# A change to a kernel

A Trainium2 kernel in Tile. Each change is traced through the code before it is run; then its result is given, and at the end why.

## The inputs

From the reference program:

~~~python
D_MODEL = 1024
BATCH = 1
SEQ = 256
DEPTH = 1
MEM_LEN = 256
POOL_WIDTH = D_MODEL // 2
POOL_WINDOWS = (2, 4, 8, 16)
POOL_GROUP = POOL_WIDTH // len(POOL_WINDOWS)
ATTN_WIDTH = D_MODEL - POOL_WIDTH
ATTN_HEAD_DIM = 64
ATTN_HEADS = ATTN_WIDTH // ATTN_HEAD_DIM
IN_WIDTH = POOL_WIDTH + 3 * ATTN_WIDTH
MOBA_BLOCK = 256
MOBA_TOPK = 3
Q_CHUNK = 16
XATTN_HEADS = 4
XATTN_HEAD_DIM = D_MODEL // XATTN_HEADS
D_FF = -(-8 * D_MODEL // (3 * 256)) * 256
DEEPNORM_ALPHA = (2.0 * DEPTH) ** 0.25
DEEPNORM_BETA = (8.0 * DEPTH) ** -0.25
LN_EPS = 1e-5
kernel_name = "hymba_pool_moba_deepnorm_layer"
_drawn_inputs = setup_inputs
def setup_inputs(seed: int = 0) -> dict:
    key = jax.random.key(seed)
    ks = jax.random.split(key, 20)
    f32 = jnp.float32
    nrm = lambda k, shape, s: jax.random.normal(k, shape, f32) * s
    L, D = DEPTH, D_MODEL
    return {
        "x": nrm(ks[0], (BATCH, SEQ, D), 1.0),
        "mem": nrm(ks[1], (BATCH, MEM_LEN, D), 1.0),
        "w_in": nrm(ks[2], (L, D, IN_WIDTH), D ** -0.5),
        "w_pool": nrm(ks[3], (L, len(POOL_WINDOWS), POOL_GROUP, POOL_GROUP), POOL_GROUP ** -0.5),
        "pool_scale": 1.0 + nrm(ks[4], (L, POOL_WIDTH), 0.02),
        "w_out": nrm(ks[5], (L, D, D), D ** -0.5 * DEEPNORM_BETA),
        "ln1_g": 1.0 + nrm(ks[6], (L, D), 0.02),
        "ln1_b": nrm(ks[7], (L, D), 0.02),
        "w_xq": nrm(ks[8], (L, D, D), D ** -0.5),
        "w_xkv": nrm(ks[9], (L, D, 2 * D), D ** -0.5),
        "w_xo": nrm(ks[10], (L, D, D), D ** -0.5 * DEEPNORM_BETA),
        "ln2_g": 1.0 + nrm(ks[11], (L, D), 0.02),
        "ln2_b": nrm(ks[12], (L, D), 0.02),
        "w_gate": nrm(ks[13], (L, D, D_FF), D ** -0.5),
        "w_up": nrm(ks[14], (L, D, D_FF), D ** -0.5),
        "w_down": nrm(ks[15], (L, D_FF, D), D_FF ** -0.5 * DEEPNORM_BETA),
        "ln3_g": 1.0 + nrm(ks[16], (L, D), 0.02),
        "ln3_b": nrm(ks[17], (L, D), 0.02),
    }
def setup_inputs(seed=0):
    import zlib
    import numpy as np
    out = dict(_drawn_inputs(seed))
    spreads = {}
    factors = {'pool_scale': 8.0,
     'ln1_b': 2.761,
     'ln2_g': 2.728,
     'ln2_b': 2.769,
     'ln3_g': 2.861,
     'ln3_b': 2.874}
    for name, (base, spread) in spreads.items():
        noise = np.random.default_rng([zlib.crc32(name.encode()), seed]).standard_normal(out[name].shape)
        drawn = base * np.exp(spread * noise) if base else spread * noise
        out[name] = __import__('jax').numpy.asarray(drawn.astype(out[name].dtype))
    for name, factor in factors.items():
        out[name] = (out[name] * factor).astype(out[name].dtype)
    return out
~~~

## The kernel

This version passes the check below.

~~~python
from contextlib import ExitStack
import concourse.bass as bass
import concourse.tile as tile
from concourse import mybir
from concourse.masks import make_identity
from concourse._compat import with_exitstack
F32 = mybir.dt.float32
F32R = mybir.dt.float32r
AF = mybir.ActivationFunctionType
OP = mybir.AluOpType
AX = mybir.AxisListType
P = 128
D = 1024
S = 256
T = S // P
KD = D // P
CW = 256
HD = 64
XH = 4
DFF = 2816
FB = DFF // P
NFC = DFF // CW
WINDOWS = (2, 4, 8, 16)
PADW = 16
ALPHA = 2.0 ** 0.25
EPS = 1e-5
NEG = -3.0e38
RAW_BUFS, W_BUFS, LATE_BUFS = 7, 8, 1
A8_BUFS = 11
PR_BUFS = 6
BUSY = 7
MIXED = (2, 0)
SINGLE = (2, 3, 6, 7)
DOWN = (1, 2, 3, 4, 5, 6, 7, 8, 10, 0, 9)
SUMMED = DOWN[:-2]
LAST = DOWN[-2:]
ALL = slice(None)
CUT = 640
def r32(t):
    return t.bitcast(F32)
class Stream:
    def __init__(self, nc, raw_pool, pool):
        self.nc, self.raw_pool, self.pool = nc, raw_pool, pool
        self.fourth, self.held_raw = {}, {}
        self.src, self.raws, self.tiles, self.homes = [], [], [], []
        self.loads, self.splits = {}, {}
        self.used, self.held = 0, True
        self.pace, self.asked = 1, 0
        self.cuts, self.casts = {}, {}
        self.late, self.ahead = None, W_BUFS
    def add(self, src, parts=2):
        n = src.shape[1] // parts
        first = len(self.src)
        self.src += [src[:, i * n:(i + 1) * n, :] for i in range(parts)]
        return range(first, len(self.src))
    def add_fourth(self, src, of):
        number = len(self.src)
        self.src.append(src)
        self.fourth[number] = of
        self.held_raw[of] = number
        return number
    def before(self, number, load):
        self.loads.setdefault(number, []).append(load)
    def before_split(self, number, split):
        self.splits.setdefault(number, []).append(split)
    def fetch(self, upto, queue):
        while len(self.raws) < min(upto, len(self.src)):
            i = len(self.raws)
            for load in self.loads.pop(i, []):
                load()
            src = self.src[i]
            if i < len(self.homes):
                raw = self.homes[i]
            else:
                raw = self.raw_pool.tile(self.shape(i), F32, tag="raw", name=f"w{i}r")
            if i in self.fourth:
                queue.dma_start(raw[:, 1:2, :], src)
            else:
                for s, q in self.cuts.get(i, [(slice(None), queue)]):
                    q.dma_start(raw[:, :, s], src[:, :, s])
            self.raws.append(raw)
    def shape(self, i):
        if i in self.fourth:
            i = self.fourth[i]
        return list(self.src[i].shape)
    def widen(self, pool):
        self.late, self.ahead = (len(self.tiles), pool), W_BUFS + LATE_BUFS + 1
    def fetch_ahead(self):
        while len(self.raws) < len(self.src):
            i, done = len(self.raws), len(self.tiles)
            waiting = [j for j in range(len(self.homes), i)
                       if self.held_raw.get(j, j) >= done]
            if len(waiting) >= RAW_BUFS:
                break
            self.fetch(i + 1, self.nc.sync)
    def prepare(self, upto, eng=None):
        nc = self.nc
        while len(self.tiles) < min(upto, len(self.src)):
            i = len(self.tiles)
            src = self.src[i]
            for split in self.splits.pop(i, []):
                split()
            self.fetch(i + 1, nc.sync)
            raw = self.raws[i]
            shape = self.shape(i)
            pool = self.pool
            tags = [{"tag": "hi"}, {"tag": "lo"}]
            if self.late and (i - self.late[0]) % self.ahead < LATE_BUFS:
                pool = self.late[1]
            elif self.late and (i - self.late[0]) % self.ahead == LATE_BUFS:
                pool, tags = self.spare, [{"tag": "pair", "bufs": 3}] * 2
            hi = pool.tile(shape, F32R, name=f"w{i}h", **tags[0])
            lo = pool.tile(shape, F32R, name=f"w{i}l", **tags[1])
            for group in self.casts.get(i, [[slice(None)]]):
                for s in group:
                    nc.scalar.copy(hi[:, :, s], raw[:, :, s])
                if i + 1 in self.fourth:
                    self.fetch(i + 2, nc.sync)
                    nxt = self.raws[i + 1]
                    nc.vector.tensor_add(nxt[:, 0], self.raws[self.fourth[i + 1]][:, 0], nxt[:, 1])
                s = slice(group[0].start, group[-1].stop)
                (eng or nc.vector).tensor_sub(lo[:, :, s], raw[:, :, s], r32(hi[:, :, s]))
            self.tiles.append((hi, lo))
            self.fetch_ahead()
    def next(self):
        if not self.held:
            self.prepare(min(self.used + self.ahead, len(self.tiles) + 1))
    def get(self, numbers, k):
        n = self.src[numbers[0]].shape[1]
        self.prepare(numbers[k // n] + 1)
        self.asked += 1
        if not self.held and self.asked % self.pace == 0:
            self.prepare(min(self.used + self.ahead, len(self.tiles) + 1))
        return self.parts_of(numbers, k)
    def parts_of(self, numbers, k):
        n = self.src[numbers[0]].shape[1]
        hi, lo = self.tiles[numbers[k // n]]
        return hi[:, k % n, :], lo[:, k % n, :]
    def rows(self, numbers):
        return sum(self.src[i].shape[1] for i in numbers)
    def done(self, numbers, k):
        n = self.src[numbers[0]].shape[1]
        if k % n == n - 1:
            self.used += 1
@with_exitstack
def decoder_layer(
    ctx: ExitStack, tc: tile.TileContext, x, x_t, mem_t, w_qkv, w_u, w_pool, w_out,
    w_mix, ln1_g, ln1_b, w_xq, w_xk, w_xkv, w_xo, ln2_g, ln2_b, w_gu, w_down, w_sum, ln3_g, ln3_b, out,
):
    nc = tc.nc
    cp = ctx.enter_context(tc.tile_pool(name="const", bufs=1))
    dram = ctx.enter_context(tc.tile_pool(name="dram", bufs=1, space=bass.MemoryType.DRAM))
    rp = ctx.enter_context(tc.tile_pool(name="raw", bufs=RAW_BUFS, side="right"))
    wp = ctx.enter_context(tc.tile_pool(name="weights", bufs=W_BUFS))
    ap = ctx.enter_context(tc.tile_pool(name="acts", bufs=A8_BUFS))
    sp = ctx.enter_context(tc.tile_pool(name="small", bufs=3))
    pa = ctx.enter_context(tc.tile_pool(name="pacc", bufs=4, space=bass.MemoryType.PSUM))
    pb = ctx.enter_context(tc.tile_pool(name="pmisc", bufs=4, space=bass.MemoryType.PSUM))
    ctx.enter_context(tc.manual_schedule())
    early = ctx.enter_context(ExitStack())
    ep = early.enter_context(tc.tile_pool(name="early", bufs=1))
    def a8(name, dt=F32):
        return ap.tile([P, KD, S], dt, tag="a8", name=name)
    def bank(name):
        return pb.tile([P, 512], F32, tag="b", name=name)
    def accbank(name):
        return pa.tile([P, 512], F32, tag="acc", name=name)
    ws = Stream(nc, rp, wp)
    ws.spare = sp
    def cols(w, c):
        return ws.add(w[c])
    def rows(w, k0, c0, nk=1, width=D):
        return ws.add(w[k0 * P:(k0 + nk) * P, c0:c0 + width].rearrange("(k p) n -> p k n", p=P), 1)
    def block(w, at, shape):
        j, n = shape
        return w[at:at + P * j * n].rearrange("(p j n) -> p j n", p=P, j=j)
    c_qk = []
    for k in range(KD):
        if k < 3:
            first = [ws.add(block(w_qkv, (2 * k + j) * P * 512, (1, 512)), 1)[0] for j in range(2)]
            c_qk.append(range(first[0], first[1] + 1))
        else:
            c_qk.append(ws.add(block(w_qkv, k * P * 1024, (2, 512)), 1))
    c_v = [ws.add(block(w_qkv, (KD + i) * P * 1024, (2, 512)), 1) for i in range(KD // 2)]
    ws.cuts[0] = [(slice(0, 256), nc.scalar), (slice(256, 512), nc.scalar)]
    ws.casts[0] = [[slice(0, 128), slice(128, 256)], [slice(256, 512)]]
    c_u = [cols(w_u, c) for c in range(2)]
    c_xk = [cols(w_xk, c) for c in range(4)]
    mix_z = dram.tile([P, 2, len(MIXED), 512], F32, name="mix_z")
    mix_w = dram.tile([P, len(MIXED), 512], F32, name="mix_w")
    c_mix = [{}, {}]
    for j in range(len(MIXED)):
        c_mix[j]["y"] = ws.add(w_mix[:, 0:2, j, :], 1)[0]
        c_mix[j]["z"] = ws.add(mix_z[:, :, j, :], 1)[0]
    c_mix[0]["o"] = ws.add(w_mix[:, 3, :, :], 1)[0]
    for j in range(len(MIXED)):
        c_mix[j]["w"] = ws.add_fourth(mix_w[:, j:j + 1, :], c_mix[j]["y"])
    c_one = [rows(w_out, k, 0) for k in SINGLE]
    c_xv = [rows(w_xkv, k, D) for k in range(KD)]
    c_xq = [cols(w_xq, c) for c in range(4)]
    c_xo = [rows(w_xo, k, 0) for k in range(KD)]
    c_gu = [ws.add(w_gu[c], 4) for c in range(NFC)]
    sum_z = dram.tile([P, 2, len(SUMMED), 512], F32, name="sum_z")
    sum_w = dram.tile([P, len(SUMMED), 512], F32, name="sum_w")
    c_dn = {}
    for j, c in enumerate(SUMMED):
        add = {"y": lambda: ws.add(w_sum[:, 0:2, j, :], 1)[0],
               "o": lambda: ws.add(w_sum[:, 3, j:min(j + 2, len(SUMMED)), :], 1)[0],
               "w": lambda: ws.add_fourth(sum_w[:, j:j + 1, :], c_dn[c]["y"]),
               "z": lambda: ws.add(sum_z[:, :, j, :], 1)[0]}
        c_dn[c] = {}
        for what in "ozyw" if c == SUMMED[-1] else "yowz" if j % 2 == 0 else "ywz":
            c_dn[c][what] = add[what]()
    for c in LAST:
        c_dn[c] = [ws.add(w_down[k * P:(k + 1) * P, :].rearrange("(k p) n -> p k n", p=P), 1)[0]
                   for k in (2 * c, 2 * c + 1)]
    xt = ap.tile([P, T, D], F32, tag="a8", name="xt")
    class Both:
        def __init__(self, name):
            self.tiles = [ap.tile([P, KD // 2, 2, S], F32R, tag="a8", name=f"{name}{i}") for i in range(2)]
        def parts(self, k, n, ts=ALL):
            t, j = self.tiles[k // 4], k % 4
            return t[:, j:j + n, 0, ts], t[:, j:j + n, 1, ts]
        def pair(self, k, ts=ALL):
            t, j = self.tiles[k // 4], k % 4
            return t[:, j, 0, ts], t[:, j, 1, ts]
        def both(self, k):
            return self.tiles[k // 4][:, k % 4].rearrange("p a s -> p (a s)")
    xT, mT = Both("xT"), Both("mT")
    def load_x():
        nc.sync.dma_start(xt, x.rearrange("(t p) d -> p t d", p=P))
    xr = a8("xr")
    home = [ap.tile([P, 4, 512], F32, tag="a8", name=f"wr{i}") for i in range(2)]
    ws.homes = [home[0][:, n:n + 1, :] for n in range(4)]
    ws.homes += [home[1][:, 0:1, :], home[1][:, 1:2, :], home[1][:, 2:4, :]]
    def load_xt(k, n=2):
        nc.sync.dma_start(xr[:, k:k + n, :], block(x_t, k * P * S, (n, S)))
    def split_xt(k, n=2):
        split(*xT.parts(k, n), xr[:, k:k + n, :])
    mr = []
    def load_mem():
        mr.append(a8("mr"))
        nc.sync.dma_start(mr[0], mem_t)
    def split_mem(k):
        split(*mT.parts(k, 4), mr[0][:, k:k + 4, :])
    pool_w = ep.tile([P, 4 * P + 4], F32, name="pool_w")
    psc = pool_w[:, 4 * P:]
    def load_pool():
        nc.sync.dma_start(pool_w, w_pool)
    gb, gbs = {}, {}
    def load_norm(tag, i, v):
        def load():
            if i not in gbs:
                gbs[i] = ap.tile([P, 2, D], F32, tag="a8", name=f"gb{i}")
            gb[tag, i] = gbs[i][:, "gb".index(tag), :]
            nc.sync.dma_start(gb[tag, i], v[None, :].to_broadcast([P, D]))
        return load
    ws.before(c_v[3][0], load_mem)
    ws.before(c_xk[1][0], load_pool)
    ws.before(c_mix[0]["y"], load_x)
    def begin_mix():
        nc.sync.dma_start(mix_z, w_mix[:, 1:3])
        nc.sync.dma_start(mix_w, w_mix[:, 1])
    ws.before(c_xk[1][1], begin_mix)
    ws.before(c_xq[2][0], load_norm("g", 2, ln2_g))
    ws.before(c_xo[0][0], load_norm("b", 2, ln2_b))
    ws.before(c_dn[5]["y"], load_norm("g", 3, ln3_g))
    ws.before(c_dn[5]["w"], load_norm("b", 3, ln3_b))
    THIRD = len(SUMMED) // 3
    def begin_sums(i):
        js = slice(i * THIRD, (i + 1) * THIRD)
        nc.sync.dma_start(sum_z[:, :, js], w_sum[:, 1:3, js])
    def begin_second(i):
        js = slice(i * THIRD, (i + 1) * THIRD)
        nc.sync.dma_start(sum_w[:, js], w_sum[:, 1, js])
    for i, c in enumerate((1, 2, 8)):
        ws.before(c_gu[c][0], lambda i=i: begin_sums(i))
        ws.before(c_gu[c][2], lambda i=i: begin_second(i))
    def add_to(dst, src):
        nc.gpsimd.dma_start(dst, src, accum_op=OP.add, max_dma_last_dim=8192)
    def add_quarters(i):
        js = slice(i * THIRD, (i + 1) * THIRD)
        add_to(sum_z[:, :, js], w_sum[:, 2:4, js])
        add_to(sum_w[:, js], sum_z[:, 1, js])
    ident = cp.tile([P, P], F32, name="ident")
    make_identity(nc, ident)
    ident_r = cp.tile([P, P], F32R, name="ident_r")
    nc.vector.tensor_copy(ident_r, ident)
    tri = ep.tile([P, S], F32, name="tri")
    nc.gpsimd.memset(tri, 0.0)
    nc.gpsimd.affine_select(
        out=tri[:, P:], in_=tri[:, P:], compare_op=OP.is_ge, fill=NEG, base=0,
        pattern=[[-1, P]], channel_multiplier=1,
    )
    cnt = ep.tile([P, PADW], F32, name="cnt")
    nc.gpsimd.iota(cnt, pattern=[[1, PADW]], base=1, channel_multiplier=0,
                   allow_small_or_imprecise_dtypes=True)
    mhalf = cp.tile([P, 96], F32, name="mhalf")[:, 0:1]
    nc.vector.memset(mhalf, -0.5)
    upad = ep.tile([P, 4, PADW + S], F32, name="upad")
    nc.vector.memset(upad[:, :, :PADW], 0.0)
    fac = ep.tile([P, 4, PADW], F32, name="fac")
    def three(ps, w, y, start, stop, part=False):
        (wa, wb), (ya, yb) = w, y
        nc.tensor.matmul(ps, wa, ya, start=start, stop=False, skip_group_check=part)
        nc.tensor.matmul(ps, wa, yb, start=False, stop=False, skip_group_check=part)
        nc.tensor.matmul(ps, wb, ya, start=False, stop=stop, skip_group_check=part)
    def pair(hl, *ix):
        return hl[0][ix], hl[1][ix]
    def proj_both(pss, numbers, yT, group=KD):
        for k0 in range(0, KD, group):
            for k in range(k0, k0 + group):
                hi, _ = ws.get(numbers, k)
                for b, ps in enumerate(pss):
                    nc.tensor.matmul(ps, hi[:, b * P:(b + 1) * P], yT.both(k), start=k == 0, stop=False,
                                     skip_group_check=True)
                yield
            for k in range(k0, k0 + group):
                _, lo = ws.parts_of(numbers, k)
                for b, ps in enumerate(pss):
                    nc.tensor.matmul(ps[:, S:], lo[:, b * P:(b + 1) * P], yT.pair(k)[0], start=False,
                                     stop=k == KD - 1, skip_group_check=True)
                ws.done(numbers, k)
                if ws.pace == 1:
                    ws.next()
                yield
    def proj_n(pss, numbers, yT, last=True):
        for k in range(KD):
            for t, ps in pss.items():
                three(ps, yT.pair(k, slice(t * P, (t + 1) * P)), ws.get(numbers, k), k == 0, k == KD - 1)
            if last:
                ws.done(numbers, k)
            yield
    def proj_rows(acc, chunks, get, pieces, first, last, free, again=False):
        last_k = sum(ws.rows(numbers) for numbers in chunks) - 1
        k0 = 0
        for numbers in chunks:
            nk = ws.rows(numbers)
            for t in sorted({piece[0] for piece in pieces}):
                for j in range(nk):
                    k = k0 + j
                    y = pair(get(k), ALL, slice(t * P, (t + 1) * P))
                    hi, lo = ws.get(numbers, j)
                    for piece in pieces:
                        if piece[0] == t:
                            s = slice(*piece[1:])
                            three(acc[piece], y, (hi[:, s], lo[:, s]), first and k == 0, last and k == last_k,
                                  again)
                    if free and t == pieces[-1][0]:
                        ws.done(numbers, j)
                    yield
            k0 += nk
    def run(gen, n=None):
        while n is None or n > 0:
            if next(gen, gen) is gen:
                return False
            n = None if n is None else n - 1
        return True
    def split(h, l, ps):
        nc.scalar.copy(h, ps)
        nc.vector.tensor_sub(l, ps, r32(h))
    def split_scaled(h, l, ps, scale):
        nc.scalar.mul(h, ps, scale)
        nc.vector.scalar_tensor_tensor(l, ps, scale, r32(h), op0=OP.mult, op1=OP.subtract)
    def transpose_tok(dst, tok, t, k0):
        ps = bank("tp")
        for k in range(4):
            nc.tensor.transpose(ps[:, k * P:(k + 1) * P], tok[:, (k0 + k) * P:(k0 + k + 1) * P], ident)
        ts = slice(t * P, (t + 1) * P)
        split(*dst.parts(k0, 4, ts), ps.rearrange("p (k t) -> p k t", k=4))
    qkT = a8("qkT")
    qT, kT = qkT[:, 0:4, :], qkT[:, 4:8, :]
    def keep_busy(n):
        ps = bank("busy")
        spark = nc.const_aps.tensor(0.0, [P, P], F32)
        for _ in range(n):
            nc.tensor.matmul(ps[:, :P], spark, spark, start=True, stop=True)
    qk = [(accbank if i < 4 else bank)(f"pqk{i}") for i in range(8)]
    def keep_qk(i):
        dst, ps = qkT[:, i, :], qk[i]
        if i < 4:
            nc.scalar.mul(dst, ps[:, S:], HD ** -0.5)
            nc.vector.scalar_tensor_tensor(dst, ps[:, :S], HD ** -0.5, dst, op0=OP.mult, op1=OP.add)
        else:
            nc.scalar.copy(dst, ps[:, S:])
            nc.vector.tensor_add(dst, ps[:, :S], dst)
    def product_qk(k):
        x_hi, x_lo = xT.pair(k)
        first, last = k == 0, k == KD - 1
        def part(i):
            hl = ws.parts_of(c_qk[k], i // 4)
            return [w[:, i % 4 * P:(i % 4 + 1) * P] for w in hl]
        def high(i):
            nc.tensor.matmul(qk[i], part(i)[0], xT.both(k), start=first, stop=False, skip_group_check=True)
        def low(i):
            nc.tensor.matmul(qk[i][:, S:], part(i)[1], x_hi, start=False, stop=last, skip_group_check=True)
        def apart(two):
            for y, at in ((x_hi, slice(0, S)), (x_lo, slice(S, 2 * S))):
                for i in two:
                    nc.tensor.matmul(qk[i][:, at], part(i)[0], y, start=y is x_hi, stop=False, skip_group_check=True)
        for j in range(2):
            ws.get(c_qk[k], j)
            if k >= 3 and j == 0:
                ws.get(c_qk[k], 1)
            blocks = range(8) if k >= 3 else range(4 * j, 4 * j + 4)
            if first and j == 0:
                for two in ((0, 1), (2, 3)):
                    apart(two)
                    for i in two:
                        low(i)
            elif last:
                for i in blocks:
                    high(i)
                    low(i)
                    keep_qk(i)
            else:
                for i in blocks:
                    high(i)
                for i in blocks:
                    low(i)
            ws.done(c_qk[k], j)
            if k >= 3:
                ws.done(c_qk[k], 1)
                break
    keep_busy(BUSY)
    for k in range(2, KD, 2):
        ws.before_split(c_qk[k][0], lambda k=k: split_xt(k))
    load_xt(0, 1)
    ws.fetch(2, nc.sync)
    load_xt(1, 1)
    ws.fetch(4, nc.sync)
    load_xt(2)
    ws.fetch(7, nc.sync)
    load_xt(4)
    ws.fetch(9, nc.sync)
    load_xt(6)
    for g, w in enumerate(WINDOWS):
        nc.vector.tensor_scalar(fac[:, g, :], cnt, float(w), 1.0 / w, op0=OP.min, op1=OP.mult)
    nc.vector.reciprocal(fac, fac)
    x0_hi, x0_lo = xT.pair(0)
    nc.vector.tensor_copy(x0_hi, xr[:, 0, :])
    nc.vector.tensor_sub(x0_lo, xr[:, 0, :], r32(x0_hi))
    ws.prepare(2)
    split_xt(1, 1)
    ws.held = False
    for k in range(KD):
        ws.held = k >= 6
        product_qk(k)
    ws.held = False
    def exps(dst, src, mx, sign=1.0):
        sm = sp.tile([P, 2], F32, name="sm", bufs=6)
        for j in range(2):
            nc.scalar.activation(dst[:, j, :], src[:, j, :], AF.Exp, bias=mx[:, j:j + 1], scale=sign,
                                 accum_out=sm[:, j:j + 1])
        return sm
    def scaled(dst, sm):
        nc.vector.reciprocal(sm, sm)
        for j in range(2):
            nc.vector.tensor_scalar(dst[:, j, :], dst[:, j, :], sm[:, j:j + 1], None, op0=OP.mult)
    def negmax(src):
        mx = sp.tile([P, 2], F32, name="mx", bufs=6)
        nc.vector.tensor_reduce(mx, src, op=OP.max, axis=AX.X, negate=True)
        return mx
    probs = {}
    def scores(hq, t):
        w = (t + 1) * P
        pss = [bank(f"ps{j}").rearrange("p (h s) -> p h s", h=2) for j in range(2)]
        for h in range(2):
            for j in range(2):
                hs = slice(j * HD, (j + 1) * HD)
                hp = 2 * hq + h
                nc.tensor.matmul(pss[j][:, h, :w], qT[hs, hp, t * P:(t + 1) * P], kT[hs, hp, :w],
                                 start=True, stop=True)
        todo = []
        for j in range(2):
            pr = sp.tile([P, 2, S], F32, name="pr", bufs=PR_BUFS)[:, :, :w]
            mx = sp.tile([P, 2], F32, name="mx", bufs=6)
            for h in range(2):
                nc.vector.tensor_tensor_reduce(pr[:, h, :], pss[j][:, h, :w], tri[:, S - w:], -1.0, -NEG,
                                               op0=OP.add, op1=OP.min, accum_out=mx[:, h:h + 1])
            todo.append((pr, exps(pr, pr, mx, -1.0)))
            probs[hq, t, j] = pr
        for pr, sm in todo:
            scaled(pr, sm)
    cT = ap.tile([P, 2, 4, S], F32R, tag="a8", name="cT")
    forms = ap.tile([P, len(MIXED), 8, P], F32, tag="a8", name="forms")
    pts, mixed = {}, {}
    def home_of(k):
        if k in SINGLE:
            return cT[:, 0, SINGLE.index(k), :], cT[:, 1, SINGLE.index(k), :]
        i, f = MIXED.index(k // 2), 2 * (k % 2)
        return forms[:, i, f:f + 2, :].rearrange("p t s -> p (t s)"), None
    def add_forms(q, eng=nc.vector):
        eng.tensor_sub(q[:, 4:6], q[:, 0:2], q[:, 1:4:2])
        eng.tensor_sub(q[:, 6], q[:, 5], q[:, 0])
        eng.tensor_add(q[:, 7], q[:, 2], q[:, 6])
    def mix_forms(i):
        t = ap.tile([P, 2, 8, P], F32R, tag="a8", name=f"mix{i}")
        mixed[i] = t[:, 0], t[:, 1]
        split(*mixed[i], forms[:, i])
    def probs_t(hp):
        p0 = bank("pt0").rearrange("p (j t) -> p j t", j=2)
        p1 = bank("pt1")[:, :S].rearrange("p (j t) -> p j t", j=2)
        for j in range(2):
            q0, q1 = probs[hp // 2, 0, j][:, hp % 2], probs[hp // 2, 1, j][:, hp % 2]
            nc.tensor.transpose(p0[:, j, :P], q0[:, :P], ident)
            nc.tensor.transpose(p0[:, j, P:], q1[:, :P], ident)
            nc.tensor.transpose(p1[:, j, :], q1[:, P:], ident)
        sb = sp.tile([P, 2, 512], F32, name="sb", tag="pair", bufs=3)
        s0, s1 = sb[:, :, :S], sb[:, :, S:S + P]
        nc.vector.tensor_copy(s0, p0)
        nc.scalar.copy(s1, p1)
        pts[hp] = s0, s1
    vt = sp.tile([P, T, 512], F32, name="vt", tag="pair", bufs=3)
    def attend(hp):
        s0, s1 = pts[hp]
        po = bank("po")
        for j in range(2):
            hs = slice(j * HD, (j + 1) * HD)
            vs = slice((2 * hp + j) * HD, (2 * hp + j + 1) * HD)
            nc.tensor.matmul(po[hs, :S], vt[:, 0, vs], s0[:, j, :], start=True, stop=False)
            nc.tensor.matmul(po[hs, P:S], vt[:, 1, vs], s1[:, j, :], start=False, stop=True)
        hi, lo = home_of(4 + hp)
        if lo is None:
            nc.scalar.copy(hi, po[:, :S])
        else:
            split(hi, lo, po[:, :S])
    sums = {}
    def windows(c):
        cur, n = upad[:, 2 * c:2 * c + 2, :], 1
        for j, g in enumerate((2 * c, 2 * c + 1)):
            while n < WINDOWS[g]:
                nxt = ep.tile([P, 2, PADW + S], F32, name="win", bufs=4)
                nc.gpsimd.tensor_add(nxt[:, j:, 2 * n - 1:], cur[:, j:, 2 * n - 1:], cur[:, j:, n - 1:PADW + S - n])
                cur, n = nxt, 2 * n
            sums[g] = cur[:, j, :]
            nc.gpsimd.tensor_mul(sums[g][:, PADW:2 * PADW], sums[g][:, PADW:2 * PADW], fac[:, g, :])
    def pool_diff(g):
        pl = upad[:, g, PADW:]
        nc.vector.scalar_tensor_tensor(pl, sums[g][:, PADW:], 1.0 / WINDOWS[g], pl, op0=OP.mult, op1=OP.subtract)
    def mix_pool(g):
        pm = bank("pm")
        nc.tensor.matmul(pm[:, :S], pool_w[:, g * P:(g + 1) * P], upad[:, g, PADW:], start=True, stop=True)
        hi, lo = home_of(g)
        nc.scalar.activation(hi, pm[:, :S], AF.Copy, bias=0.0, scale=psc[:, g:g + 1])
        if lo is not None:
            nc.vector.scalar_tensor_tensor(lo, pm[:, :S], psc[:, g:g + 1], r32(hi),
                                           op0=OP.mult, op1=OP.subtract)
    def do_v():
        pieces = [(t, 0, 512) for t in range(T)]
        acc = {piece: accbank("pv") for piece in pieces}
        yield from proj_rows(acc, c_v, xT.pair, pieces, True, True, True)
        for piece in pieces:
            nc.scalar.copy(vt[:, piece[0], :], acc[piece])
    def do_u():
        for c in range(2):
            pss = [accbank("pu") for _ in range(2)]
            yield from proj_both(pss, c_u[c], xT)
            for f, ps in enumerate(pss):
                y = upad[:, 2 * c + f, PADW:]
                nc.scalar.copy(y, ps[:, S:])
                nc.vector.tensor_add(y, ps[:, :S], y)
            windows(c)
            if c == 0:
                add_to(mix_w, mix_z[:, 1])
    xkT = (a8("xkTh", F32R), a8("xkTl", F32R))
    def split_both(hi, lo, left, pss):
        for f, ps in enumerate(pss):
            nc.scalar.copy(hi[:, f], ps[:, :S])
        for f, ps in enumerate(pss):
            nc.vector.tensor_sub(left[:, f], ps[:, :S], r32(hi[:, f]))
        for f, ps in enumerate(pss):
            nc.vector.tensor_add(lo[:, f], ps[:, S:], left[:, f])
    def do_xk():
        for c in range(4):
            pss = [accbank("pxk") for _ in range(2)]
            yield from proj_both(pss, c_xk[c], mT, KD if c else 4)
            left = sp.tile([P, 2, S], F32, name="xkl", tag="pr", bufs=PR_BUFS)
            split_both(*[y[:, 2 * c:2 * c + 2, :] for y in xkT], left, pss)
    v, u, xk = do_v(), do_u(), do_xk()
    ws.pace = 3
    run(v, 2)
    scores(0, 0)
    scores(0, 1)
    run(v)
    run(u, 4)
    add_to(mix_z, w_mix[:, 2:4])
    probs_t(0)
    run(u, 6)
    scores(1, 0)
    probs_t(1)
    run(u, 6)
    split_mem(0)
    split_mem(4)
    run(u, 6)
    attend(0)
    scores(1, 1)
    attend(1)
    pool_diff(0)
    pool_diff(1)
    run(u)
    run(xk, 7)
    ws.held = True
    run(xk, 5)
    probs_t(2)
    mix_pool(0)
    ws.held = False
    run(xk, 8)
    probs_t(3)
    mix_pool(1)
    for i in range(len(MIXED)):
        add_forms(forms[:, i], nc.gpsimd)
    pool_diff(2)
    run(xk, 8)
    pool_diff(3)
    ws.pace = 2
    run(xk, 8)
    attend(2)
    attend(3)
    mix_pool(2)
    mix_pool(3)
    run(xk, 4)
    for i in range(len(MIXED)):
        mix_forms(i)
    run(xk)
    ws.pace = 1
    early.close()
    late = ctx.enter_context(tc.tile_pool(name="late", bufs=LATE_BUFS))
    rows_of = {}
    class Norm:
        def __init__(self, i, t, tok, dst=None):
            self.i, self.tok = i, tok
            if t == 0:
                rows_of[i] = ap.tile([P, T, D], F32, tag="a8", name=f"r{i}")
            self.r = rows_of[i][:, t, :]
            self.dst = self.r if dst is None else dst
            self.st = sp.tile([P, 4, 6], F32, name="st")
            self.n = 0
        def add(self, c0, c1, acc):
            self.sum(c0, c1, acc)
            self.measure(c0, c1)
        def sum(self, c0, c1, acc):
            s = slice(c0, c1)
            nc.vector.scalar_tensor_tensor(self.r[:, s], self.tok[:, s], ALPHA, acc, op0=OP.mult, op1=OP.add)
        def measure(self, c0, c1, src=None):
            nc.vector.bn_stats(self.st[:, self.n, :], self.r[:, c0:c1] if src is None else src)
            self.n += 1
        def stats(self):
            self.mv = sp.tile([P, 2], F32, name="mv")
            nc.vector.bn_aggr(self.mv, self.st[:, :self.n, :])
            self.rs = sp.tile([P, 1], F32, name="rs")
            nc.vector.tensor_scalar(self.rs, self.mv[:, 1:2], EPS, None, op0=OP.add)
            nc.gpsimd.tensor_tensor(self.rs, self.rs, mhalf, op=OP.pow)
        def centre(self, c0, c1, src=None):
            s = slice(c0, c1)
            r = self.r[:, s]
            nc.vector.scalar_tensor_tensor(r, r if src is None else src, self.mv[:, 0:1], gb["g", self.i][:, s],
                                           op0=OP.subtract, op1=OP.mult)
        def scale(self, c0, c1):
            s = slice(c0, c1)
            nc.vector.scalar_tensor_tensor(self.dst[:, s], self.r[:, s], self.rs, gb["b", self.i][:, s],
                                           op0=OP.mult, op1=OP.add)
        def scale_apart(self, c0, c1):
            s = slice(c0, c1)
            nc.scalar.activation(self.dst[:, s], self.r[:, s], AF.Copy, bias=0.0, scale=self.rs)
            nc.gpsimd.tensor_add(self.dst[:, s], self.dst[:, s], gb["b", self.i][:, s])
        def finish(self):
            self.stats()
            for half in HALVES:
                self.centre(*half)
            for half in HALVES:
                self.scale(*half)
    HALVES = ((0, 512), (512, D))
    PIECES = tuple((t, *half) for t in range(T) for half in HALVES)
    def project(chunks, get, held, homes, pieces=PIECES):
        acc = {piece: home("acc") for piece, home in zip(PIECES, homes)}
        if pieces != PIECES:
            (*_, (_, _, c), _), last = pieces, PIECES[-1]
            acc[pieces[-2]], acc[pieces[-1]] = acc[last][:, :c - last[1]], bank("acc")[:, :last[2] - c]
        head, rest = chunks[:-held], chunks[-held:]
        done = sum(ws.rows(numbers) for numbers in head)
        if head:
            yield from proj_rows(acc, head, get, PIECES, True, pieces != PIECES, True)
        ws.prepare(ws.used + ws.ahead)
        ws.prepare(ws.used + ws.ahead, nc.gpsimd)
        ws.held = True
        for piece in pieces:
            yield from proj_rows(acc, rest, lambda k: get(done + k), [piece], not head or piece[1] % 512 != 0, True,
                                 piece == pieces[-1], bool(head) and pieces != PIECES)
            yield piece, acc[last] if pieces != PIECES and piece == pieces[-2] else acc[piece]
    def until(gen):
        for got in gen:
            if got is not None:
                return got
    load_norm("g", 1, ln1_g)()
    load_norm("b", 1, ln1_b)()
    h1 = ap.tile([P, T, D], F32, tag="a8", name="h1")
    PLAN = {"y": ((0, 2, 2), (1, 3, 7)), "z": ((1, 5, 5), (0, 7, 4)), "w": ((0, 4, 3), (1, 6, 6))}
    mm = {n: accbank(f"m{n}") for n in (2, 3, 1, 6)}
    mm |= {n: bank(f"m{n}") for n in (5, 7, 4, 0)}
    def mix_pairs():
        def product(what, c, half, of, n, form):
            number = c_mix[c][what]
            ws.prepare(number + 1)
            hi, lo = ws.tiles[number]
            three(mm[n], pair(mixed[of], ALL, form), (hi[:, half], lo[:, half]), of == 0, True, True)
        for what, j in (("y", 0), ("z", 0), ("y", 1), ("z", 1), ("o", 0), ("w", 0), ("w", 1)):
            for half, of, n, form in ([(0, 0, 1, 0), (1, 1, 1, 0)] if what == "o" else
                                      [(half, j, n, form) for half, n, form in PLAN[what]]):
                product(what, j, half, of, n, form)
                ws.next()
                yield
            ws.used += 1
            ws.next()
    class Shared:
        def __init__(self, norms, m):
            self.norms, self.m = norms, m
            self.sums = [sp.tile([P, 512], F32, name=name, tag="pr", bufs=PR_BUFS) for name in ("m1", "u2", "u3")]
        def residual(self, t, half, y):
            norm, s = self.norms[t], slice(*half)
            nc.vector.scalar_tensor_tensor(norm.r[:, s], norm.tok[:, s], ALPHA, y, op0=OP.mult, op1=OP.add)
        def combine(self, *rows):
            m, (m1, u2, u3) = self.m, self.sums
            lower, upper = HALVES
            if 0 in rows:
                nc.scalar.copy(m1, m[1])
                self.residual(0, lower, m[1])
                nc.vector.tensor_add(u2, m[6], m1)
                self.residual(0, upper, m[5])
            if 1 in rows:
                nc.vector.tensor_add(u3, m[7], u2)
                self.residual(1, upper, m[5])
            for t in rows:
                r = self.norms[t].r[:, slice(*upper)]
                nc.vector.tensor_sub(r, r, (u2, u3)[t])
            if 1 in rows:
                self.residual(1, lower, u3)
    def add(norm, c0, c1, acc):
        nc.vector.tensor_add(norm.r[:, c0:c1], acc, norm.r[:, c0:c1])
    def mix_ones():
        ws.prepare(ws.used + ws.ahead)
        ws.prepare(ws.used + ws.ahead, nc.gpsimd)
        ws.held = True
        for piece, n in zip(PIECES, (2, 3, 4, 0)):
            yield from proj_rows({piece: mm[n]}, c_one, lambda k: (cT[:, 0, k], cT[:, 1, k]), [piece], n == 0, True,
                                 piece == PIECES[-1], True)
            yield piece, mm[n]
    run(mix_pairs())
    norms = [Norm(1, t, xt[:, t, :], h1[:, t, :]) for t in range(T)]
    mix = mix_ones()
    run(mix, 1)
    shared = Shared(norms, mm)
    for t, norm in enumerate(norms):
        shared.combine(t)
        for half in HALVES:
            add(norm, *half, until(mix)[1])
            norm.measure(*half)
        if t == 0:
            norm.stats()
            for half in HALVES:
                norm.centre(*half)
            for half in HALVES:
                norm.scale_apart(*half)
    run(mix)
    ws.held = False
    for _ in range(2):
        ws.next()
    norm.finish()
    h1T = Both("h1T")
    xv = [ap.tile([P, T, D], F32R, tag="a8", name=f"xv{i}") for i in range(2)]
    def do_xv():
        acc = {piece: accbank("xv") for piece in PIECES}
        yield from proj_rows(acc, c_xv, mT.pair,
                             PIECES, True, True, True)
        for t, c0, c1 in PIECES:
            split(xv[0][:, t, c0:c1], xv[1][:, t, c0:c1], acc[t, c0, c1])
    gv = do_xv()
    run(gv, 8)
    for t in range(T):
        for k0 in (0, 4):
            transpose_tok(h1T, h1[:, t, :], t, k0)
            run(gv, 2)
    run(gv)
    oT = (a8("oTh", F32R), a8("oTl", F32R))
    xqT, xpr, xpt = {}, {}, {}
    def do_xq(h):
        pss = [(bank if h == 0 else accbank)("pxq") for _ in range(2)]
        yield from proj_both(pss, c_xq[h], h1T)
        xqT[h] = hi, lo = [sp.tile([P, 2, S], F32R, name=f"xq{i}", tag="pr", bufs=PR_BUFS) for i in range(2)]
        left = sp.tile([P, 2, S], F32, name="xql", tag="pr", bufs=PR_BUFS)
        for f, ps in enumerate(pss):
            nc.scalar.mul(hi[:, f], ps[:, :S], 256 ** -0.5)
            nc.vector.scalar_tensor_tensor(left[:, f], ps[:, :S], 256 ** -0.5, r32(hi[:, f]),
                                           op0=OP.mult, op1=OP.subtract)
            nc.vector.scalar_tensor_tensor(lo[:, f], ps[:, S:], 256 ** -0.5, left[:, f],
                                           op0=OP.mult, op1=OP.add)
    def xscores(h):
        ps = bank("xs").rearrange("p (t s) -> p t s", t=2)
        q_hi, q_lo = xqT[h]
        order = [(t, kk, q_hi, k) for t in range(T) for kk in range(2) for k in xkT]
        order += [(t, kk, q_lo, xkT[0]) for t in range(T) for kk in range(2)]
        for n, (t, kk, q, k) in enumerate(order):
            nc.tensor.matmul(ps[:, t, :], q[:, kk, t * P:(t + 1) * P], k[:, 2 * h + kk], start=n == 0,
                             stop=q is q_lo and kk == 1, skip_group_check=True)
        pr = sp.tile([P, 2, S], F32, name="xpr", tag="pr", bufs=PR_BUFS)
        scaled(pr, exps(pr, ps, negmax(ps)))
        xpr[h] = pr
    def xprobs_t(h):
        pp = bank("xpt").rearrange("p (s t) -> p s t", s=2)
        for s in range(2):
            for t in range(T):
                nc.tensor.transpose(pp[:, s, t * P:(t + 1) * P], xpr[h][:, t, s * P:(s + 1) * P], ident)
        st = sp.tile([P, 2, 2, S], F32R, name="xst", tag="pair", bufs=3)
        xpt[h] = st[:, 0], st[:, 1]
        split(*xpt[h], pp)
    def xattend(h):
        po = bank("xo").rearrange("p (d t) -> p d t", d=2)
        for dd in range(2):
            for s in range(2):
                c = h * 256 + dd * P
                three(po[:, dd, :], pair(xv, ALL, s, slice(c, c + P)), pair(xpt[h], ALL, s), s == 0, s == 1)
        split(oT[0][:, 2 * h:2 * h + 2, :], oT[1][:, 2 * h:2 * h + 2, :], po)
    xq = [do_xq(h) for h in range(XH)]
    run(xq[0])
    run(xq[1], 7)
    xscores(0)
    run(xq[1])
    run(xq[2], 3)
    xprobs_t(0)
    run(xq[2], 4)
    xscores(1)
    run(xq[2])
    run(xq[3], 3)
    xprobs_t(1)
    run(xq[3], 4)
    xscores(2)
    xattend(0)
    run(xq[3])
    h2T = Both("h2T")
    h2 = ap.tile([P, T, D], F32, tag="a8", name="h2")
    xo = project(c_xo, lambda k: (oT[0][:, k], oT[1][:, k]), 4, (accbank,) * 4)
    xattend(1)
    run(xo, 1)
    xprobs_t(2)
    run(xo, 2)
    xscores(3)
    xattend(2)
    run(xo, 3)
    xprobs_t(3)
    run(xo, 2)
    xattend(3)
    norm = Norm(2, 0, h1[:, 0, :], h2[:, 0, :])
    for half in HALVES:
        norm.add(*half, until(xo)[1])
    norm.finish()
    norm = Norm(2, 1, h1[:, 1, :], h2[:, 1, :])
    acc0 = until(xo)[1]
    warm = sp.tile([P, 40], F32, name="warm", bufs=1)[:, 0:1]
    nc.scalar.activation(warm, mhalf, AF.Silu, bias=0.0, scale=1.0)
    run(xo, 3)
    norm.add(*HALVES[0], acc0)
    transpose_tok(h2T, h2[:, 0, :], 0, 0)
    norm.add(*HALVES[1], until(xo)[1])
    norm.stats()
    transpose_tok(h2T, h2[:, 0, :], 0, 4)
    for half in HALVES:
        norm.centre(*half)
        norm.scale(*half)
    run(xo)
    gT, shared = {}, []
    def gated_parts(c):
        if c in SUMMED:
            t = (late if c == 8 else ap).tile([P, 2, 8, P], F32R, tag="a8", name=f"g{c}")
            gT[c] = t[:, 0], t[:, 1]
            return
        if not shared:
            shared.append(ap.tile([P, 2, 8, P], F32R, tag="a8", name="go"))
        j = LAST.index(c)
        gT[c] = tuple(shared[0][:, n, 4 * j:4 * j + 4] for n in range(2))
    def gated_pair(c, k, t):
        return pair(gT[c], ALL, 2 * k + t)
    sg0 = sp.tile([P, T, CW], F32, name="sg", tag="pr", bufs=PR_BUFS)
    def gated_row(t, ps):
        sg = sg0[:, t, :]
        nc.scalar.activation(sg, ps[:, :CW], AF.Silu, bias=0.0, scale=1.0)
        nc.vector.tensor_mul(sg, sg, ps[:, CW:])
    def gated_t():
        pt = bank("pgt").rearrange("p (f t) -> p f t", f=2)
        for t in range(T):
            for f in range(2):
                nc.tensor.transpose(pt[:, f, t * P:(t + 1) * P], sg0[:, t, f * P:(f + 1) * P], ident)
        gated_parts(0)
        split(gT[0][0], gT[0][1], pt.rearrange("p f (t s) -> p (f t) s", t=T))
    class Gated:
        def __init__(self, c, pss):
            self.c, self.pss = c, pss
            self.forms = sp.tile([P, 8, P], F32, name="sq", tag="pair", bufs=3)
            gate = self.forms[:, 0:4].rearrange("p (f t) s -> p f (t s)", f=2)
            self.sums = [gate, sp.tile([P, 2, S], F32, name="sg", tag="pr", bufs=PR_BUFS)]
        def add(self):
            for i, y in enumerate(self.sums):
                for f in range(2):
                    ps = self.pss[2 * i + f]
                    nc.scalar.copy(y[:, f, :], ps[:, S:])
                    nc.vector.tensor_add(y[:, f, :], ps[:, :S], y[:, f, :])
        def multiply(self):
            gate, up = self.sums
            nc.scalar.activation(gate, gate, AF.Silu, bias=0.0, scale=1.0)
            nc.vector.tensor_mul(gate, gate, up)
        def split(self):
            gated_parts(self.c)
            hi, lo = gT[self.c]
            q, n = self.forms, 4
            if self.c in SUMMED:
                n = 8
                add_forms(q)
            split(hi[:, :n], lo[:, :n], q[:, :n])
    first = [bank("pg") for t in range(T)]
    gu0 = proj_n({0: first[0]}, c_gu[0], h2T, False)
    run(gu0, 7)
    transpose_tok(h2T, h2[:, 1, :], 1, 0)
    run(gu0)
    gated_row(0, first[0])
    transpose_tok(h2T, h2[:, 1, :], 1, 4)
    ws.held = False
    run(proj_n({1: first[1]}, c_gu[0], h2T))
    gated_row(1, first[1])
    left = None
    for c in range(1, NFC):
        pss = [(accbank if c % 2 else bank)("pg") for _ in range(4)]
        if c == 3:
            ws.widen(late)
            for i in range(2):
                add_quarters(i)
        if c == 7:
            add_quarters(2)
        gu = proj_both(pss, c_gu[c], h2T, KD if c < NFC - 3 else 4)
        run(gu, 2)
        if left:
            left.multiply()
        run(gu, 2)
        if left:
            left.split()
        else:
            run(gu, 4)
            gated_t()
        if c == NFC - 1:
            run(gu, 7)
            ws.held = True
        run(gu)
        left = Gated(c, pss)
        left.add()
    ws.held = False
    ws.next()
    def store(t, y, c0, c1, queue=nc.sync):
        queue.dma_start(out[t * P:(t + 1) * P, c0:c1], y[:, c0:c1])
    m = {n: accbank(f"m{n}") for n in (1, 2, 3, 5)}
    m |= {n: bank(f"m{n}") for n in (7, 6, 4, 0)}
    begun = set()
    def into(n, y, w, cols=ALL, ps=None):
        three((m[n] if ps is None else ps)[:, cols], y, w, n not in begun, True, True)
        begun.add(n)
    def summed(c):
        nxt = SUMMED[min(SUMMED.index(c) + 1, len(SUMMED) - 1)]
        plan = {"y": ((0, c, 2, 2), (1, c, 3, 7)), "z": ((1, c, 5, 5), (0, c, 7, 4)),
                "w": ((0, c, 4, 3), (1, c, 6, 6)), "o": ((0, c, 1, 0), (1, nxt, 1, 0))}
        order = c_dn[c]
        if c == SUMMED[-1]:
            plan["o"], order = plan["o"][:1], "ozwy"
        for what in order:
            number = c_dn[c][what]
            ws.prepare(number + 1)
            for half, of, n, form in plan[what]:
                into(n, pair(gT[of], ALL, form), tuple(a[:, half] for a in ws.tiles[number]))
                ws.next()
                yield
            ws.used += 1
            ws.next()
    QUARTERS = {2: (0, 0, 512), 3: (0, 512, D), 4: (1, 0, 512), 0: (1, 512, D)}
    def pieces():
        for group in (((2, 0, 512),), ((3, 0, 512),), ((4, 0, 512),), ((0, 0, 256),), ((0, 256, 512),)):
            n, c0, c1 = group[0]
            ps = accbank("acc")[:, :c1 - c0] if c0 else None
            for part in rest if c0 else ():
                nc.tensor.matmul(ps, ident_r, part, start=part is rest[0], stop=False, skip_group_check=True)
            for c in LAST:
                for k, number in enumerate(c_dn[c]):
                    ws.prepare(number + 1)
                    for n, c0, c1 in group:
                        t, first, _ = QUARTERS[n]
                        w = pair(ws.tiles[number], ALL, 0, slice(first + c0, first + c1))
                        if ps is None:
                            into(n, gated_pair(c, k, t), w, slice(c0, c1))
                        else:
                            three(ps, gated_pair(c, k, t), w, False, True, True)
                    yield
            for n, *_ in group:
                yield m[n] if ps is None else ps
    def down():
        for c in SUMMED:
            yield from summed(c)
    dn = down()
    run(dn, 2)
    left.multiply()
    run(dn, 1)
    left.split()
    run(dn)
    norms = [Norm(3, t, h2[:, t, :]) for t in range(T)]
    Shared(norms, m).combine(0, 1)
    rest = [sp.tile([P, CW], F32R, name=f"rest{i}", tag="pr", bufs=PR_BUFS) for i in range(2)]
    nc.scalar.copy(rest[0], norms[1].r[:, 768:])
    dn = pieces()
    norm = norms[0]
    for half in HALVES:
        add(norm, *half, until(dn))
        norm.measure(*half)
    nc.vector.tensor_sub(rest[1], norms[1].r[:, 768:], r32(rest[0]))
    norm.stats()
    for half in HALVES:
        norm.centre(*half)
    for half in HALVES:
        norm.scale_apart(*half)
    store(0, norm.r, 0, D)
    norm = norms[1]
    add(norm, *HALVES[0], until(dn))
    norm.measure(*HALVES[0])
    add(norm, 512, 768, until(dn)[:, :256])
    norm.measure(512, 768)
    acc = until(dn)
    norm.measure(768, D, acc)
    norm.stats()
    norm.centre(768, D, acc)
    norm.centre(CUT, 768)
    norm.centre(0, CUT)
    diag = sp.tile([P, P], F32, name="diag", tag="pr", bufs=PR_BUFS)
    nc.scalar.activation(diag, ident, AF.Copy, bias=0.0, scale=norm.rs)
    ps = bank("end")[:, :D - CUT]
    nc.tensor.matmul(ps, ident, gb["b", 3][:, CUT:], start=True, stop=False)
    nc.tensor.matmul(ps, diag, norm.r[:, CUT:], start=False, stop=True)
    norm.scale(0, 512)
    store(1, norm.r, 0, 512)
    nc.scalar.copy(norm.r[:, CUT:], ps)
    store(1, norm.r, CUT, D, nc.scalar)
    norm.scale(512, CUT)
    store(1, norm.r, 512, CUT)
    run(dn)
_INS = ["x", "x_t", "mem_t", "w_qkv", "w_u", "w_pool", "w_out", "w_mix", "ln1_g", "ln1_b", "w_xq", "w_xk",
        "w_xkv", "w_xo", "ln2_g", "ln2_b", "w_gu", "w_down", "w_sum", "ln3_g", "ln3_b"]
def kernel(**inputs):
    import numpy as np
    import concourse.bacc as bacc
    from concourse.bass_utils import run_bass_kernel_spmd
    nc = bacc.Bacc("TRN2", target_bir_lowering=False, num_devices=1, dynamic_dma_scratch_size=1024)
    arrays, args = {}, []
    given = {name: np.asarray(a).reshape(np.shape(a)[1:]) for name, a in inputs.items()}
    def transposed(a):
        return a.reshape(S, KD, P).transpose(2, 1, 0)
    def chunks(w):
        return w.reshape(KD, P, -1, CW).transpose(2, 1, 0, 3)
    given["w_pool"] = np.concatenate([given["w_pool"].transpose(1, 0, 2).reshape(P, 4 * P),
                                      given["pool_scale"].reshape(4, P).T], axis=1)
    def blocks(a, groups):
        a = a.reshape(-1, P, a.shape[1])
        return np.concatenate([a[g].transpose(1, 0, 2).ravel() for g in groups])
    w_in, pairs = given["w_in"], [[k, k + 1] for k in range(0, KD, 2)]
    given["x_t"] = blocks(given["x"].T, [[0], [1]] + pairs[1:])
    given["mem_t"] = transposed(given["mem"])
    first = w_in[:3 * P, 512:1536].reshape(3, P, 2, 512).transpose(0, 2, 1, 3)
    given["w_qkv"] = np.concatenate([first.ravel(), w_in[3 * P:, 512:1536].ravel(), blocks(w_in[:, 1536:], pairs)])
    given["w_u"], given["w_xk"] = chunks(given["w_in"][:, :512]), chunks(given["w_xkv"][:, :D])
    given["w_xq"] = chunks(given["w_xq"])
    given["w_gu"] = np.concatenate([chunks(given["w_gate"]), chunks(given["w_up"])], axis=3)
    def quarters(w, which):
        w = w.reshape(-1, 2, P, 2, 512)[list(which)]
        return np.stack([w[:, i, :, j].transpose(1, 0, 2) for i, j in ((1, 0), (1, 1), (0, 1), (0, 0))], axis=1)
    given["w_sum"], given["w_mix"] = quarters(given["w_down"], SUMMED), quarters(given["w_out"], MIXED)
    for name in _INS:
        a = np.ascontiguousarray(given[name])
        arrays[f"in_{name}"] = a
        args.append(nc.dram_tensor(f"in_{name}", a.shape, mybir.dt.from_np(a.dtype), kind="ExternalInput").ap())
    args.append(nc.dram_tensor("out_0", (S, D), F32, kind="ExternalOutput").ap())
    with tile.TileContext(nc) as tc:
        decoder_layer(tc, *args)
    r = run_bass_kernel_spmd(nc, [arrays], core_ids=[0])
    return r.results[0]["out_0"].reshape(1, S, D)
~~~

## The check

Each version is built for the chip and then run in the instruction-level simulator with its race detector on. The run must end, and the outputs must be finite and agree with the reference within bounds. A version can fail by a data race, a semaphore race, a deadlock, NaN or inf, wrong values, a read of memory that it has not written, or a refusal by the build. The simulator fills memory that was never written with NaN and refuses most reads of bytes that still belong to an earlier tile. Tile gives a tile its slot at its first write; tiles of one tag take their slots in the order in which the code first writes them, while other ready work may be reordered; a deadlock over slots is found when the kernel is built.

## Change 1, to the kernel above

~~~diff
--- before.py
+++ after.py
@@ -1037,6 +1037,17 @@
     ps = bank("end")[:, :D - CUT]
     nc.tensor.matmul(ps, ident, gb["b", 3][:, CUT:], start=True, stop=False)
     nc.tensor.matmul(ps, diag, norm.r[:, CUT:], start=False, stop=True)
+    w, y = ws.tiles[-1][0][:, 0, :P], ws.tiles[-1][1][:, 0, :512]
+    upper_rows, lower_rows = slice(0, HD), slice(HD, P)
+    def behind(rows, n, width):
+        banks = [accbank("behind") for _ in range(4)]
+        for i in range(n):
+            s = rows[i % len(rows)]
+            nc.tensor.matmul(banks[i % 4][:, :width], w[s], y[s, :width], start=True, stop=True,
+                             skip_group_check=True)
+    behind((ALL,), 4, 512)
+    behind((upper_rows, lower_rows), 12, 512)
+    behind((upper_rows, lower_rows), 8, 256)
     norm.scale(0, 512)
     store(1, norm.r, 0, 512)
     nc.scalar.copy(norm.r[:, CUT:], ps)
~~~

### Trace

1. The diff has one hunk, placed after the two matmuls into `bank("end")`.
- It names `w`, `y`: slices of `ws.tiles[-1]`, the hi and lo tiles of the last weight chunk, both float32r in SBUF.
- It names the partition slices `upper_rows` = 0:64 and `lower_rows` = 64:128.
- `behind` takes four new tiles of pool `pa`, tag "acc" (bufs=4), per call, and issues `n` matmuls with `start=True, stop=True`.
- There are three calls: 4 matmuls on all rows at width 512, 12 on alternating halves at 512, and 8 on alternating halves at 256.

2. Are `w` and `y` written and in bounds? The last source added is `c_dn[9][1]` (`LAST` = (0, 9)), rows 19·128 to 20·128 of `w_down`, shape [128, 1, 1024]. `pieces()` calls `ws.prepare(number + 1)` for it in the first group, so `ws.tiles[-1]` is this pair. `nc.scalar.copy(hi...)` and `tensor_sub(lo...)` write all 1024 columns. `w` is [128, 128] and `y` is [128, 512], both inside the tile. No later tile of their tags exists to take the slots.

3. Are the operands legal? Both are float32r, as in `three`. The output is fp32 PSUM, at most 512 columns, which is one bank. With `s` = 64:128, `w[s]` and `y[s]` both start at partition 64, and the output starts at partition 0 with 128 partitions. The Trainium skill, "TensorE: Matmul & The Clock Gate", allows tile positions at 0/32/64/96 when they match the operands' start partitions. They match here.

4. Can the "acc" slots be had? Before the hunk they hold `m[2]`, `m[3]`, `m[5]` and the `accbank("acc")` of the last group, which took the slot of `m[1]`. The readers of `m[5]` are in `combine`, and those of `m[2]` and `m[3]` are the `add` calls for `norms[0]`. The last tile is read by `norm.measure(768, D, acc)` and `norm.centre(768, D, acc)`. All of these precede the hunk and none depends on a new matmul. `ps` of "end" is in pool `pb`. The closing `run(dn)` allocates nothing. Calls 2 and 3 need only the previous call's tiles released, and those have TensorE writers alone, so no cycle forms.

5. Call 1: i = 0..3, rows `ALL`, banks 0..3, one write each. Every matmul uses the whole array and has its own tile.

6. Call 2: the row index is `i % 2` and the bank is `i % 4`.
- i=0 upper→B0, i=1 lower→B1, i=2 upper→B2, i=3 lower→B3.
- i=4 upper→B0, i=7 lower→B3, i=11 lower→B3.

Does one tile get writes from two row tiles? Since 2 divides 4, B0 and B2 see only rows 0:64, and B1 and B3 see only rows 64:128. The Trainium skill, "PSUM — Partial Sum Buffer", warns that two TensorE writes from different row tiles of one tiling mode into one bank and quadrant collide. Adjacent matmuls here differ in row tile, but they go to different live tiles, hence different banks. Repeated writes to one tile come from the same row tile, and that page has matmuls starting and completing in program order.

7. Call 3 repeats the parity: i=0 upper→C0, i=1 lower→C1, i=4 upper→C0, i=7 lower→C3, columns 0:256. Inside the call each tile again has one row tile.

8. Does a bank change row tile between calls? This depends on which slot each new tile gets.
- B0..B3 are last written at i = 8, 9, 10, 11, so they are released in that order.
- C0..C3 are first written in code order, and all four slots are taken until B0 is released.
- C0 therefore gets the slot of B0, C1 that of B1, and so on: upper follows upper, lower follows lower.
- From call 1 to call 2, a half-row write follows a full-row write, four matmuls back. The two share array rows, and the new tile's first write depends on the release of the old tile.

The allocator's lines are not printed. The matching of slots rests on the release order above.

9. Do the new writes touch results? Nothing reads the "behind" tiles. `start=True` clears written-bits only in its own bank, and the old groups there are finished and read. On TensorE the preceding instruction is the `diag` matmul into "end", a `pb` bank, and nothing follows the last added matmul. `nc.scalar.copy(norm.r[:, CUT:], ps)` reads "end" while TensorE writes `pa` banks, which is a different bank. The products are of finite weights, so they are finite. No wait is removed.

10. No certain fault was found. The possible ones, in the order they would be met, are a refusal of a float32r matmul on a 64-row tile at partition 64, then a bank conflict at a slot handover. The riskiest access is the lower-row matmul issued beside an upper-row one. `s = rows[i % len(rows)]` together with `banks[i % 4]` closes it, because each tile keeps one row tile. The added matmuls are filler and the outputs are computed as before. The forecast is a pass.

Verdict before the run: it passes the check (chance of passing: 72 in 100).

### Result

The version passed the check. It also gave the right result on a Trainium2 chip.

## Why change 1 passed

A near version failed with a data race:

~~~text
PsumBankConflict: PSUM bank conflict (core 0): PE WRITE(behind_3751) and the earlier PE WRITE(behind_3751) both use PSUM bank 4, partitions 0-31, and nothing orders them: the earlier instruction is PE instruction #1943 and engine PE is only synchronized with PE instructions through #1941. PSUM collision: two Tensor Engine matmuls from different row tiles (stationary operands at SBUF partitions 0 and 64, tiling mode 64x128) write the same PSUM bank quadrant (partitions 0-127 and 0-127) without ordering. The PE array runs different row tiles of one tiling mode concurrently; on trn2 this is NRT error 1004 (PSUM_COLLISION) at 4 or more fp32 columns per matmul and silently wrong sums at 1-2 colum [cut]
~~~

From that version to this one:

~~~diff
--- before.py
+++ after.py
@@ -1041,8 +1041,8 @@
     upper_rows, lower_rows = slice(0, HD), slice(HD, P)
     def behind(rows, n, width):
-        banks = [bank("behind") for _ in range(3)]
+        banks = [accbank("behind") for _ in range(4)]
         for i in range(n):
             s = rows[i % len(rows)]
-            nc.tensor.matmul(banks[i % 3][:, :width], w[s], y[s, :width], start=True, stop=True,
+            nc.tensor.matmul(banks[i % 4][:, :width], w[s], y[s, :width], start=True, stop=True,
                              skip_group_check=True)
     behind((ALL,), 4, 512)
~~~

The risk lies in the two calls `behind((upper_rows, lower_rows), ...)`, where neighbouring matmuls alternate between stationary rows 0:64 and 64:128. The deciding rule is in the Trainium skill, "PSUM — Partial Sum Buffer": two TensorE writes from different row tiles of one tiling mode into one bank and quadrant collide, and program order does not separate them. The message states the same rule.

`s = rows[i % len(rows)]` stands in both versions. Here `banks[i % 4]` protects it: 2 divides 4, so banks 0 and 2 get only `upper_rows`, banks 1 and 3 only `lower_rows`.

The near version uses three tiles and `banks[i % 3]`. In the call with `n` = 12, bank 0 is written at i = 0 (upper), 3 (lower), 6 (upper) and 9 (lower). The message shows this: both writes are to one tile, `behind_3751`, with stationary operands at partitions 0 and 64 in mode 64x128, and PE is synchronized only through #1941 while the earlier write is #1943. The pair is likely i = 0 and i = 3; the message does not give the trips. Three `accbank` tiles, or four `bank` tiles: not run.

Nothing reads the "behind" tiles, so the outputs are unchanged; the chip run gave the right result.

The trace in hindsight. Step 6 decided it: the parity of `i % 2` against `i % 4` keeps one row tile per PSUM tile, which is what the near version breaks.

Two steps rested on allocator behaviour that is not printed: step 4, "took the slot of `m[1]`", and step 8, "C0 therefore gets the slot of B0". The result confirms neither matching; it shows only that the race detector found no conflict at the handovers between calls.

Both doubts of step 10 are settled for this version: the build accepted float32r operands on a 64-row tile at partition 64, and no handover conflict was reported.

To carry over. When matmuls alternate the start partition of their operands (row tiles) and cycle through PSUM tiles by a second modulus, list for each tile which row tiles write it. Within one tiling mode, each bank and quadrant of a tile must see one row tile unless something beyond queue order separates the writes.
